# A change to a kernel

A Trainium2 kernel in raw Bass. Each change is traced through the code before it is run; then its result is given, and at the end why.

## The inputs

From the reference program:

~~~python
D_MODEL = 1024
BATCH = 1
SEQ = 256
DEPTH = 1
D_MIX = D_MODEL
NSA_HEADS = 8
NSA_KV_GROUPS = 2
NSA_HEAD_DIM = 64
NSA_HPG = NSA_HEADS // NSA_KV_GROUPS
CMP_BLOCK = 32
CMP_STRIDE = 16
CMP_HIDDEN = 256
SLC_BLOCK = 64
SLC_TOPK = 8
WINDOW = 512
FORCE_SCORE = 1e4
GLA_HEADS = 4
GLA_DK = 64
GLA_DV = 128
GLA_GATE_RANK = 16
GLA_TAU = 16.0
GLA_CHUNK = 64
ROPE_THETA = 500000.0
ROT_DIM = NSA_HEAD_DIM // 4
D_FF = 2816
CONV_W = 3
EPS = 1e-6
Q_BLOCK = 64
NEG = -1e30
NSA_Q_W = NSA_HEADS * NSA_HEAD_DIM
NSA_KV_W = NSA_KV_GROUPS * NSA_HEAD_DIM
GLA_QK_W = GLA_HEADS * GLA_DK
GLA_V_W = GLA_HEADS * GLA_DV
IN_SPLITS = [NSA_Q_W, 6 * NSA_KV_W, 3 * NSA_HEADS, GLA_QK_W, GLA_QK_W, GLA_V_W, GLA_GATE_RANK, GLA_V_W]
D_IN = sum(IN_SPLITS)
GRID_W = 64
D_CONV = 1024
CONV_WIDTH = 3
N_HEADS = 8
N_KV_HEADS = 2
HEAD_DIM = 128
AXIS_DIM = HEAD_DIM // 2
ROPE_THETA_2 = 10000.0
Q_BLOCK_2 = 128
D_Q = N_HEADS * HEAD_DIM
D_KV = N_KV_HEADS * HEAD_DIM
N_GROUPS = 8
EXPERTS_PER_GROUP = 8
def setup_inputs(seed=0):
    out = dict(first_inputs(seed))
    for name, value in second_inputs(seed + 1).items():
        if name != "x":
            out[name + "_2"] = value
    return out
def setup_inputs(seed=0):
    import zlib
    import numpy as np
    out = dict(_drawn_inputs(seed))
    spreads = {}
    factors = {'nsa_q_norm': 3.837,
     'nsa_k_norm': 4.188,
     'cmp_pos_k': 5.382,
     'norm1_g_2': 2.675,
     'q_norm_g_2': 8.0,
     'k_norm_g_2': 8.0,
     'norm2_g_2': 3.097}
    for name, (base, spread) in spreads.items():
        noise = np.random.default_rng([zlib.crc32(name.encode()), seed]).standard_normal(out[name].shape)
        drawn = base * np.exp(spread * noise) if base else spread * noise
        out[name] = __import__('jax').numpy.asarray(drawn.astype(out[name].dtype))
    for name, factor in factors.items():
        out[name] = (out[name] * factor).astype(out[name].dtype)
    return out
~~~

## The kernel

This version passes the check below. Parts that the changes do not touch are left out, as marked.

~~~python
from contextlib import ExitStack
import numpy as np
import concourse.bass as bass
from concourse import mybir
F32 = mybir.dt.float32
I32 = mybir.dt.int32
U32 = mybir.dt.uint32
ALU = mybir.AluOpType
ACT = mybir.ActivationFunctionType
AX = mybir.AxisListType
P = 128
S = 256
D = 1024
KC = D // P
EPS = 1e-6
NEG = -1e30
QH, HD, G = 8, 64, 2
# ... lines 18 to 22 left out
FCH = FF // P
# ... lines 24 to 28 left out
NE, NG, EPG, DE = 64, 8, 8, 512
CAP = 32
ROUNDS = S // CAP
PAIRS = NE // 2
UNITS_PAIR = 6
# ... lines 34 to 42 left out
def shape_constants():
# ... lines 44 to 56 left out
    put("slot_iota", np.broadcast_to(np.arange(CAP) + 1, (P, CAP)))
# ... lines 58 to 78 left out
U_FFN = len(UNITS)
# ... lines 80 to 84 left out
UNIT = {n: i for i, n in enumerate(UNITS)}
RING = 4
RING_SLOT = ([_u % RING for _u in range(U_FFN)] + [2 + _k % 2 for _k in range(FCH // 2)] + [0, 1, 3]
# ... lines 88 to 96 left out
PROD = {n: i for i, (n, _) in enumerate(PRODUCTS)}
BANKS = [(2 * (_i % 2), 2 * (_i % 2) + 1) for _i in range(len(PRODUCTS))]
BANKS[PROD["gout"]] = BANKS[PROD["gv"]]
BANKS[PROD["wout_h1"]] = (3, 4)
def earlier(step):
    return max((s for s in range(step) if BANKS[s] == BANKS[step]), default=None)
def emptied(engine, step, bank):
    flat = "".join(e for _, e in PRODUCTS[:step]) + PRODUCTS[step][1][:bank + 1]
    return flat.count(engine)
def filled(step, bank):
    return 2 * step + bank + 1
# ... lines 108 to 111 left out
SCHEDULE2 += [("turn", 0, 0), ("part", "cb0", 0), ("turn", 1, 0)]
# ... lines 113 to 118 left out
SEVENS = ["gc", "wco", "ga", "wao"]
# ... lines 120 to 126 left out
def two_blocks(nc, t, out):
    with ExitStack() as ctx:
        def sb(name, shape, dt=F32):
            return ctx.enter_context(nc.sbuf_tensor(name, shape, dt))
        def sem(name):
            return ctx.enter_context(nc.semaphore(name))
        ps = ctx.enter_context(nc.psum_tensor("ps", [P, 8, 512], F32))
# ... lines 134 to 145 left out
        moe_hid = sb("moe_hid", [P, DE])
# ... lines 147 to 149 left out
        sel = sb("sel", [P, 2, 2 * CAP])
# ... lines 151 to 159 left out
        def carve(flat):
            at = [0]
            def take(*shape):
                n = int(np.prod(shape))
                v = flat[:, at[0]:at[0] + n]
                at[0] += n
                assert at[0] <= flat.shape[1]
                if len(shape) == 2:
                    v = v.rearrange("p (a b) -> p a b", a=shape[0])
                elif len(shape) == 3:
# ... lines 170 to 178 left out
        DENSE_AT = {RING_SLOT[UNIT[n]]: at for n, at in (("wao0", 4), ("wao1", 5), ("wo0", 9), ("wo1", 10))}
        def dense_at(slot):
            return arena[:, DENSE_AT[slot], :]
# ... lines 182 to 245 left out
        def down_at(i):
            place = ((arena[:, 6, :], arena[:, 7, :], flat1[:, 10240:12288], dense_slot("downA"), dense_slot("downB"),
                      dense_slot("downC"))[(0, 0, 1, 1, 2, 3, 3, 4, 4, 5, 5)[i]])
            at = (0, 1, 0, 1, 0, 0, 1, 0, 1, 0, 1)[i] * 2048
            return place[:, at:at + 2048].rearrange("p (a n) -> p a n", a=2)
# ... lines 251 to 258 left out
            return dense_at(RING_SLOT[UNIT[name]])
        MOE_SLOTS = [arena[:, i, :] for i in (0, 1, 2, 4, 5, 6, 7, 9, 10, 8, 3)]
        NSLOT = len(MOE_SLOTS)
        SLOTS_EVEN, SLOTS_ODD = (1, 2, 3, 0, 4, 5), (6, 7, 8, 0, 9, 10)
        def moe_slot(p, k):
            return ((SLOTS_EVEN if p else (0, 1, 2, 3, 4, 5)), SLOTS_ODD)[p % 2][k]
        def moe_turn(p, k):
            at = moe_slot(p, k)
# ... lines 267 to 272 stand in the diff
        cmax = kept(1).bitcast(I32)
        m1 = carve(moe_turned.rearrange("p a b -> p (a b)"))
        lg = m1(2, NG + NE)
        g8, e8 = m1(2, 8), m1(2, 8)
        gi8u, ei8u = m1(2, 8).bitcast(U32), m1(2, 8).bitcast(U32)
# ... lines 278 to 291 left out
        UP, GT, DN, HT = 4, 5, 6, 7
# ... lines 293 to 301 left out
        moe_loaded = [sem(f"moe_loaded{i}") for i in range(NSLOT)]
# ... lines 303 to 318 left out
        TURNED = {n: i + 1 for i, n in enumerate(("prm", "gates", "qk", "hidden", "khat", "kc", "probs"))}
        SQUARED = {n: i + 1 for i, n in enumerate(("k", "q", "gla"))}
        NORMED = {n: i + 1 for i, n in enumerate(("k", "q", "kc", "gla"))}
# ... lines 322 to 325 left out
        gate_logits, gate_abs, gate_log, cum_ready = (sem(n) for n in ("gate_logits", "gate_abs", "gate_log", "cum_ready"))
        exps_ready, gla_qk_ready, khat_ready, khat_rows = (sem(n) for n in ("exps_ready", "gla_qk_ready", "khat_ready", "khat_rows"))
        att_filled, att_masked, ds_filled, ds_taken, states_ready = (sem(n) for n in (
            "att_filled", "att_masked", "ds_filled", "ds_taken", "states_ready"))
        gla_o, gla_taken, gla_on, gla_turned, gla_oT, sil_ready = (sem(n) for n in (
# ... lines 331 to 341 stand in the diff
            "scores2", "nmx_2", "exp2", "scaled2", "turned2", "pT2", "o2", "o2T_ready"))
        seven_filled, seven_copied, seven_sums, w_sums7_ready, x_sums7_ready = (sem(n) for n in (
            "seven_filled", "seven_copied", "seven_sums", "w_sums7_ready", "x_sums7_ready"))
        sig_ready, merged, m_turned, mrg_ready = (sem(n) for n in ("sig_ready", "merged", "m_turned", "mrg_ready"))
# ... lines 346 to 358 stand in the diff
        def w_in_view(w, c0, n):
            return t[w][:, c0:c0 + n].rearrange("(p c) n -> p c n", c=KC)
        def w_nat_view(w, c0, n):
            return t[w][:, c0:c0 + n].rearrange("(c p) n -> p c n", p=P)
        w_down = t["w_down"].rearrange("(a p) n -> p a n", p=P)
        def unit_loads(name, slot):
            full = dense_at(slot).rearrange("p (c n) -> p c n", c=KC)
            if name[:2] == "up":
                k = int(name[2:])
                up = dense_at(slot).rearrange("p (c g n) -> p c g n", c=KC, g=2)
                return [(up[:, :, g, :], w_in_view("w_up", g * FF + k * 256, 256)) for g in range(2)]
            if name[:4] == "down":
                a = {"downA": 10, "downB": 14, "downC": 18}[name]
                return [(dense_at(slot).rearrange("p (a n) -> p a n", a=4), w_down[:, a:a + 4, :])]
# ... lines 373 to 380 left out
            if name in ("cmp1k", "cmp1v"):
                src = t["cmp_w1_k" if name == "cmp1k" else "cmp_w1_v"]
                return [(dense_at(slot).rearrange("p (c n) -> p c n", n=256),
                         src.rearrange("(c p) n -> p c n", p=P))]
# ... lines 385 to 389 left out
            src = {"wout": "w_out", "wco": "w_conv_out_2", "wao": "w_attn_out_2", "wo": "w_o_2"}[name[:-1]]
            return [(full, w_nat_view(src, 512 * m, 512))]
# ... lines 392 to 398 left out
        def _(sp):
            for half in range(2):
                sp.dma_start(h_res[:, half, :], t["x"][half * P:(half + 1) * P, :]).then_inc(x_in, 16)
            def released(u):
                return u + 1
            def static_units(lo, hi):
                for u in range(lo, hi):
                    if slot_before(u) is not None:
                        sp.wait_ge(dense_used, released(slot_before(u)))
                    for dst, src in unit_loads(UNITS[u], RING_SLOT[u]):
                        sp.dma_start(dst, src).then_inc(dense_loaded[RING_SLOT[u]], 16)
            sp.dma_start(consts[:, 0:P], t["consts"][:, 0:P]).then_inc(ident_in, 16)
            static_units(0, 1)
            sp.dma_start(consts[:, P:N_KEPT], t["consts"][:, P:N_KEPT]).then_inc(consts_in, 16)
            sp.dma_start(consts_rest, t["consts"][:, N_KEPT:N_CONST]).then_inc(consts_in, 16)
            static_units(1, U_FFN + 3)
            sp.wait_ge(hT_dve, 12)
            sp.wait_ge(hT_act, 12)
            sp.dma_start(arena[:, 6, :].rearrange("p (a n) -> p a n", a=4), w_down[:, 0:4, :]).then_inc(down_loaded, 16)
            static_units(U_FFN + 3, U_FFN + 4)
            sp.dma_start(arena[:, 7, :].rearrange("p (a n) -> p a n", a=4), w_down[:, 4:8, :]).then_inc(down_loaded, 16)
            static_units(U_FFN + 4, U_FFN + 5)
            sp.dma_start(down_at(4), w_down[:, 8:10, :]).then_inc(down_loaded, 16)
            static_units(U_FFN + 5, U_FFN + 6)
            static_units(UNIT["downA"], UNIT["downB"])
            static_units(U_FFN + 6, U_FFN + 7)
# ... lines 425 to 430 stand in the diff
                return sp.dma_start(MOE_SLOTS[slot].rearrange("p (e n) -> p e n", e=2), src.rearrange("e p n -> p e n"))
            def load_whole(slot, k, expert):
                src = t[("w1", "w1", "w3", "w3", "w2", "w2")[k]][expert, :, :]
                return sp.dma_start(MOE_SLOTS[slot], src.rearrange("o p n -> p (o n)"))
            def moe_wait(pair, k):
                at = moe_slot(pair, k)
# ... lines 437 to 443 stand in the diff
                elif at < 3:
                    sp.wait_ge(attn2_done, 1)
                elif at in (5, 6):
                    sp.wait_ge(m_turned, 4)
                elif at == NSLOT - 1:
                    sp.wait_ge(gathered, 1)
                else:
# ... lines 451 to 457 stand in the diff
                        load = load_whole(moe_slot(pair, k), k, slice(2 * pair + k % 2, 2 * pair + k % 2 + 1))
                    load.then_inc(moe_loaded[moe_slot(pair, k)], 16)
            sp.wait_ge(slots_ready, 1)
            fullest = nc.sync.value_load(cmax[0:1, 0:1], min_val=0, max_val=S)
            sp.wait_ge(scattered, SCATTERED_FIRST)
            with nc.sync.If(fullest > CAP):
                with nc.sync.Fori(0, (ROUNDS - 1) * PAIRS) as i:
                    g = i % PAIRS
                    sp.wait_ge(y_filled, i + PAIRS)
                    for k in range(UNITS_PAIR):
                        load_whole(k, k, bass.ds(g * 2 + k % 2, 1)).then_inc(over_loaded, 16)
            for half in range(2):
                for n, done in ((0, out_dve), (1, out_act)):
                    sp.wait_ge(done, half + 1)
                    sp.dma_start(out[half * P:(half + 1) * P, n * 512:(n + 1) * 512], h[:, half, n * 512:(n + 1) * 512]
                                 ).then_inc(out_done, 16)
            sp.wait_ge(out_done, 64)
        @block.gpsimd
        def _(pool):
# ... lines 477 to 479 left out
            for i, n in enumerate(("attn_norm", "ffn_norm", "norm1_g_2", "norm2_g_2")):
                pool.dma_start(gcol[:, i, :], t[n].rearrange("o (p c) -> p (o c)", c=KC)).then_inc(gcol_in, 16)
            for dst, src in ((A[0:88, :], cw[0:88, :]), (A[88:104, :], t["pe_k"].rearrange("(a b) n -> a (b n)", b=2)),
# ... lines 483 to 489 left out
                pool.dma_start(dst, src).then_inc(rows_in, 16)
            pool.dma_start(wgate2[0:16, :], t["gla_w_gate2"]).then_inc(small_in, 16)
            for i, n in enumerate(("cmp_w2_k", "cmp_w2_v")):
# ... lines 493 to 508 left out
        def _(pe):
            mm = nc.tensor.matmul
            turn = nc.tensor.transpose
            def slot_view(u):
                return dense_at(RING_SLOT[u]).rearrange("p (c n) -> p c n", c=KC)
            def norm_turn(k, src, half):
                view = src.rearrange("p a (n c) -> p a c n", c=KC)
                pe.wait_ge(xn_ready, 2 * k + half + 1)
                for c in range(KC):
                    last = turn(norm_bank(k, c, half), view[:, half, c, :], ident)
# ... lines 519 to 523 left out
            def wait_bank(step, bank):
                prior = earlier(step)
                if prior is not None:
                    eng = PRODUCTS[prior][1][bank]
                    pe.wait_ge(emptied_sem[eng], emptied(eng, prior, bank))
# ... lines 529 to 533 left out
            def part(name, xT, rows, q):
                u, step = UNIT[name], PROD[name]
# ... lines 536 to 539 left out
                at = BANKS[step][bank]
                if q % 2 == 0:
                    wait_bank(step, bank)
                if q == 1:
                    release_last()
                if rows:
                    for c in range(4 * (q % 2), 4 * (q % 2) + 4):
                        last = mm(ps[:, at, :], xT[:, c, bank * P:(bank + 1) * P], w[:, c, :],
                                  start=(c == 0), stop=(c == KC - 1))
                else:
                    o = ps[:, at, (q % 2) * S:(q % 2 + 1) * S]
                    for c in range(KC):
                        last = mm(o, w[:, c, q * P:(q + 1) * P], xT[:, c, :], start=(c == 0), stop=(c == KC - 1))
                if q % 2 == 1:
                    last.then_inc(bank_filled, 1)
                if q == 3:
                    unreleased.append(step)
            pe.wait_ge(zeroed, 5)
            zeros = attT.rearrange("p a b -> p (a b)")
            for _ in range(4):
                mm(ps[:, 7, :], zeros[:, 0:P], zeros[:, 0:512], start=True, stop=True)
# ... lines 561 to 566 left out
            for i in range(2):
                for c in range(KC):
                    last = mm(ps[:, 0, i * S:(i + 1) * S], w[:, c, i * P:(i + 1) * P], hT[:, c, :],
                              start=(c == 0), stop=(c == KC - 1))
            last.then_inc(bank_filled, 1)
            for c in range(KC):
                r0 = 64 * (c % 2)
                last = mm(ps[r0:r0 + 40, 1, 0:S], w[:, c, 256:296], hT[:, c, :], start=(c < 2), stop=(c >= KC - 2),
# ... lines 575 to 579 left out
            turn(ps[:, 7, 0:122], prm_rows[0:122, 0, :], ident[0:122, 0:122])
            turn(ps[:, 7, 128:249], prm_rows[0:121, 1, :], ident[0:121, 0:121]).then_inc(tile_turned, 1)
# ... lines 582 to 584 left out
            for half in range(2):
                last = turn(ps[:, 6, half * 64:half * 64 + 40], gg[0:40, half * P:(half + 1) * P], ident[0:40, 0:40])
# ... lines 587 to 589 left out
            for c in range(2):
                last = mm(ps[:, 7, c * S:(c + 1) * S], wgate2[0:16, c * P:(c + 1) * P], gg[0:16, :],
# ... lines 592 to 601 left out
            for j in range(4):
                for half in range(2):
                    turn(ps[:, 4 + j // 2, (j % 2) * S + half * P:(j % 2) * S + (half + 1) * P],
                         zq[:, half, j * P:(j + 1) * P], ident)
            for br in range(2):
                for half in range(2):
                    last = turn(ps[:, 6, br * S + half * P:br * S + (half + 1) * P],
# ... lines 609 to 617 left out
            for c in range(16):
                for i in range(2):
                    windows = kk[:, i, :, :].rearrange("p a b -> p (a b)")[:, 2 * c:2 * c + CMP_STRIDE * (CMP_ROWS - 1) + 1:CMP_STRIDE]
                    last = mm(ps[64 * i:64 * i + CMP_ROWS, 7, 0:256], windows, w1_cmp[i][:, c, :],
# ... lines 622 to 626 left out
            def scores_of1(k):
# ... lines 628 to 630 left out
                for lo, keys, at in ((0, P, 0), (P, S, P)):
                    for g in range(G):
                        r = slice(HD * g, HD * g + HD)
                        last = mm(ps[:, 4 + g, at:at + keys], qT[r, j, lo:lo + P], kT[r, br, 0:keys],
                                  start=True, stop=True)
                last.then_inc(scores1, 1)
            def turn_of1(k):
# ... lines 638 to 641 left out
                for g in range(G):
                    for blk in range(3):
                        last = turn(ps[:, 6 + g, blk * P:(blk + 1) * P], s_buf[:, k % 2, g, blk * P:(blk + 1) * P], ident)
                last.then_inc(turned1, 1)
            def out_of1(k):
# ... lines 647 to 651 left out
                at = (j % 2) * S
                for kb in range(2):
                    for g in range(G):
                        r, vcol = slice(HD * g, HD * g + HD), br * 256 + P + g * HD
                        last = mm(ps[r, 2, at + kb * P:at + S], zkv[:, kb, vcol:vcol + HD],
                                  pT[:, k % 2, g, kb * S:kb * P + S], start=(br == 0 and kb == 0), stop=False,
                                  skip_group_check=True)
                if br == 1:
                    r = slice(64 * (j % 2), 64 * (j % 2) + 64)
                    last = mm(ps[:, 2, at:at + S], vblk[r, :], pcT[r, j // 2, :], start=False, stop=True,
                              skip_group_check=True)
                last.then_inc(o1, 1)
            def gla_att(e):
                for n in range(4):
                    hh, half = e + 2 * (n // 2), n % 2
                    r0 = GDK * e
                    last = mm(ps[:, 3, n * P:(n + 1) * P], kt[r0:r0 + GDK, hh // 2, half * P:(half + 1) * P],
# ... lines 669 to 699 left out
            def wout(half, n, gla, between=None):
                w = slot_view(UNIT[f"wout{n}"])
                at = BANKS[PROD[f"wout_h{half}"]][n]
# ... lines 703 to 744 left out
            turn(ps[:, 7, 256:256 + NCMP], ckv[0:NCMP, 0:P], ident[0:NCMP, 0:NCMP]).then_inc(tile_turned, 1)
# ... lines 746 to 824 left out
            def ffn_up(s, loaded, k):
                slot = RING_SLOT[U_FFN + s]
                up = dense_at(slot).rearrange("p (c g n) -> p c g n", c=KC, g=2)
                pe.wait_ge(dense_loaded[slot], loaded)
                for a in range(2):
                    pe.wait_ge(ff_read_act, 2 * (2 * k + a) + 1)
                    pe.wait_ge(ff_read_dve, 2 * (2 * k + a) + 1)
# ... lines 832 to 835 left out
                    last.then_inc(ff_filled, 1)
                    if a == 0:
                        pe.wait_ge(ff_filled, 2 * k)
# ... lines 839 to 841 left out
            def first_up(a, half):
                up = dense_at(RING_SLOT[u0]).rearrange("p (c g n) -> p c g n", c=KC, g=2)
                for g in range(2):
                    for c in range(KC):
                        last = mm(ps[:, a, g * S + half * P:g * S + (half + 1) * P], up[:, c, g, a * P:(a + 1) * P],
                                  hT[:, c, half * P:(half + 1) * P], start=(c == 0), stop=(c == KC - 1))
                if half:
                    last.then_inc(ff_filled, 1)
# ... lines 850 to 862 left out
            def wait_down(i):
# ... lines 864 to 869 left out
                if i == 0:
                    pe.wait_ge(ff_act, 2 * NPAIR - 1)
                if i == NPAIR - 1:
                    pe.wait_ge(ff_act, 2 * NPAIR + 1)
# ... lines 874 to 906 left out
            for n, i in enumerate((5, 6, 7, 8, 9, 10, 0, 1, 2, 3, 4)):
                if n == 5:
                    norm_turn(2, xn2, 0)
                last = mm(ps[:, 1, :], act_all[:, 2 * i + 1, P:S], down_at(i)[:, 0, 512:1024],
# ... lines 911 to 914 left out
            def scores_of(k):
                if k == 0:
                    pe.wait_ge(q2T_dve, 2)
                elif k == 1:
# ... lines 919 to 921 left out
                for half in range(2):
                    last = mm(ps[:, 4 + k % 2, half * S:(half + 1) * S], q2T[:, k, half * P:(half + 1) * P],
                              k2T[:, k // 4, :], start=True, stop=True)
                last.then_inc(scores2, 1)
            def attend(k):
                if 1 <= k <= H2:
# ... lines 928 to 931 left out
                    for kb in range(2):
                        for half in range(2):
                            last = turn(ps[:, 6, kb * S + half * P:kb * S + (half + 1) * P],
                                        p2[:, i % 2, half * S + kb * P:half * S + (kb + 1) * P], ident)
                    last.then_inc(turned2, 1)
                if k >= 2:
# ... lines 938 to 941 left out
                    for kb in range(2):
                        last = mm(ps[:, 7, (i % 2) * S:(i % 2 + 1) * S], v2[:, kb, (i // 4) * P:(i // 4 + 1) * P],
# ... lines 944 to 949 left out
            for kind, a, q in SCHEDULE2:
# ... lines 951 to 962 left out
                elif kind == "turn":
# ... lines 964 to 967 left out
                    for bank, heads in TURNS2[a]:
                        for n, hh in enumerate(heads):
                            for half in range(2):
                                last = turn(ps[:, bank, n * S + half * P:n * S + (half + 1) * P],
# ... lines 972 to 977 left out
            def seven(g, x, release):
                name = SEVENS[g]
                u0, u1 = UNIT[name + "0"], UNIT[name + "1"]
                w0, w1 = slot_view(u0), slot_view(u1)
# ... lines 982 to 984 left out
                for n, product in enumerate(ORDER7):
# ... lines 986 to 999 left out
                    for c in range(4):
                        lhs = {1: x[:, c, 0:P], 2: x[:, 4 + c, 0:P], 4: x[:, 4 + c, P:S], 5: sums[:, 0, c, :],
                               6: sums[:, 0, c, :], 3: sums[:, 0, c, :], 7: sums[:, 1, c, :]}[product]
                        rhs = {1: w0[:, c, :], 2: w0[:, 4 + c, :], 3: w1[:, 4 + c, :], 4: w1[:, c, :],
                               5: w_sum_a[:, c, :], 6: w_sum_a[:, c, :], 7: w_sum_b[:, c, :]}[product]
                        last = mm(bank7(g, product), lhs, rhs, start=(c == 0 and product not in (2, 3)), stop=(c == 3),
# ... lines 1006 to 1021 left out
            def turn_m(half, n):
                pe.wait_ge(merged, 5 + [(1, 1), (0, 0), (0, 1), (1, 0)].index((half, n)))
                for c in range(4):
                    last = turn(ps[:, M_BANK[half, n], c * P:(c + 1) * P],
# ... lines 1026 to 1030 left out
            pe.wait_ge(cbz_ready, 4)
# ... lines 1032 to 1036 left out
            def wo(half, n):
                u, step = UNIT[f"wo{n}"], PROD[f"wo_h{half}"]
                if not half:
                    pe.wait_ge(dense_loaded[RING_SLOT[u]], dense_loads(u))
                for c in range(KC):
# ... lines 1042 to 1045 left out
                    last = mm(ps[:, BANKS[step][n], :], mrg[:, c, half * P:(half + 1) * P], slot_view(u)[:, c, :],
                              start=(c == 0), stop=(c == KC - 1))
                last.then_inc(bank_filled, 1)
            def turn_h(half, n, banks):
                pe.wait_ge(bank_emptied_dve, emptied("D", PROD[f"wo_h{half}"], n))
                for c in range(4):
                    last = turn(ps[:, banks[c // 2], c * P:(c + 1) * P], h_res[:, half, (4 * n + c) * P:(4 * n + c + 1) * P], ident)
                last.then_inc(h_turned, 1)
            def logits(half, n):
# ... lines 1055 to 1060 left out
                for c in range(4 * n, 4 * n + 4):
                    last = mm(ps[:, 6 - half, 0:NG + NE], hT[:, c, half * P:(half + 1) * P], router_w[:, c, :],
# ... lines 1063 to 1083 left out
            mm(ps[:, 6, 0:NE], before, assign[:, 0, :], start=True, stop=True).then_inc(ranks_ready, 1)
            logits(1, 1)
            hview = h.rearrange("p a (c n) -> p a c n", c=KC)
            def gather_pair():
                for c in range(KC):
                    for half in range(2):
                        last = mm(ps[:, GT, c * 2 * CAP:(c + 1) * 2 * CAP], hview[:, half, c, :], sel[:, half, :],
                                  start=(half == 0), stop=(half == 1))
                last.then_inc(gathered, 1)
            def gather_first(half):
                for c in range(KC):
                    last = mm(ps[:, 2 + c // 4, (c % 4) * 2 * CAP:(c % 4 + 1) * 2 * CAP], hview[:, half, c, :], sel[:, half, :],
# ... lines 1096 to 1098 left out
            def expert_up(x, units, halved, half, done):
                for c in range(4 * half, 4 * half + 4):
                    for k in range(4):
                        w, at = (units[2 * half + k // 2], (k % 2) * 2048 + (c % 4) * DE) if halved else (units[k], c * DE)
                        last = mm(ps[k * CAP:(k + 1) * CAP, UP, :], x[:, c, (k % 2) * CAP:(k % 2 + 1) * CAP],
                                  w[:, at:at + DE], start=(c == 0), stop=(c == KC - 1))
                last.then_inc(done, 1)
            def turn_pair(done):
                for half in range(2):
                    turn(ps[:, HT, 256 + half * P:256 + (half + 1) * P], selw[:, half, :, :].rearrange("p k s -> p (k s)"),
                         ident)
                rows = hid.rearrange("p (n m) -> p m n", m=4)
                for m in range(4):
                    last = turn(ps[:, HT, m * 64:(m + 1) * 64], rows[:, m, :], ident[0:64, 0:64])
                last.then_inc(done, 1)
            def expert_down(a, units, halved, half, done):
                for m in range(2 * half, 2 * half + 2):
                    for k in range(4):
                        w, at = (units[4 + half], (k % 2) * 2048 + (m % 2) * D) if halved else (units[4 + k % 2], m * D)
                        at += (k // 2) * 512
                        last = mm(ps[k * CAP:(k + 1) * CAP, DN, :], a[:, m * 64 + (k % 2) * CAP:m * 64 + (k % 2 + 1) * CAP],
                                  w[:, at:at + 512], start=(m == 0), stop=(m == 3))
                last.then_inc(done, 1)
            def scatter(sT, done, by_half=False):
                for half in range(2):
                    for n in range(2):
                        rows = slice(64 * n, 64 * n + 64)
                        last = mm(ps[:, 2 * half + n, :], sT[rows, half * P:(half + 1) * P], moe_y[rows, :],
                                  start=False, stop=False, skip_group_check=True)
# ... lines 1128 to 1134 stand in the diff
            mm(ps[:, 7, 0:NE], ones, assign[:, 0, :], start=True, stop=False)
            mm(ps[:, 0, :], ident, h_res[:, 0, 0:512], start=True, stop=False, skip_group_check=True)
            pe.wait_ge(assigned, 2)
            mm(ps[:, 7, 0:NE], before, assign[:, 1, :], start=False, stop=True).then_inc(ranks_ready, 1)
            mm(ps[:, 6, NE:2 * NE], ones, assign[:, 0, :], start=True, stop=False)
            mm(ps[:, 6, NE:2 * NE], ones, assign[:, 1, :], start=False, stop=True).then_inc(ranks_ready, 1)
            mm(ps[:, 1, :], ident, h_res[:, 0, 512:1024], start=True, stop=False, skip_group_check=True)
# ... lines 1142 to 1151 stand in the diff
                        pe.wait_ge(hid_ready, p)
                    if not half:
                        pe.wait_ge(xg_ready, p + 2)
                    expert_up(xg, units, halved, half, (up_half, up_filled)[half])
                    if p and half == (p < PAIRS - 1):
                        pe.wait_ge(y_ready, p)
                        scatter(selwT, scattered)
                if p == 0:
                    for n in range(2):
                        rows = h[:, 1, :].rearrange("p (c n) -> p n c", c=KC)[:, n * 64:(n + 1) * 64, :]
                        mm(ps[:, 2 + n, :], ident, rows, start=True, stop=False, skip_group_check=True)
                    pe.wait_ge(slots_ready, 1)
                if p + 1 < PAIRS:
                    pe.wait_ge(sel_ready, p + 3)
                    pe.wait_ge(xg_ready, p + 2)
                    gather_pair()
                pe.wait_ge(selw_ready, p + 1)
# ... lines 1169 to 1171 left out
                for half in range(2):
                    for k in (4 + half,) if halved else range(4, 4 if half else 6):
                        wait_unit(p, k)
                    expert_down(aT, units, halved, half, (down_half, y_filled)[half])
            def pair_turn(p, i):
# ... lines 1177 to 1183 stand in the diff
                pe.wait_ge(xg_ready, i * 2 + (p + 2))
                expert_up(xg, units, False, 0, up_half)
                expert_up(xg, units, False, 1, up_filled)
                pe.wait_ge(y_ready, i * 2 + p)
                scatter(selwT, scattered)
                pe.wait_ge(sel_ready, i * 2 + (p + 3))
                gather_pair()
                pe.wait_ge(selw_ready, i * 2 + (p + 1))
                pe.wait_ge(hid_ready, i * 2 + (p + 1))
                turn_pair(hid_turned)
                pe.wait_ge(aT_ready, i * 2 + (p + 1))
                loaded(4)
                loaded(5)
                expert_down(aT, units, False, 0, down_half)
                expert_down(aT, units, False, 1, y_filled)
            pair_step(0)
            with nc.tensor.Fori(0, len(LOOPED) // 2) as i:
                pair_turn(1, i)
                pair_turn(2, i)
            pair_step(PAIRS - 1)
            pe.wait_ge(y_ready, PAIRS)
            scatter(selwT, scattered, by_half=True)
            fullest = nc.tensor.value_load(cmax[0:1, 0:1], min_val=0, max_val=S)
            with nc.tensor.If(fullest > CAP):
                with nc.tensor.Fori(0, (ROUNDS - 1) * PAIRS) as i:
                    pe.wait_ge(sel_ready, i + SEL_FIRST + 1)
                    gather_pair()
                    pe.wait_ge(over_loaded, i * 96 + 96)
                    pe.wait_ge(xg_ready, i + PAIRS + 2)
                    expert_up(xg, MOE_SLOTS, False, 0, up_half)
                    expert_up(xg, MOE_SLOTS, False, 1, up_filled)
# ... lines 1215 to 1217 left out
                    expert_down(aT, MOE_SLOTS, False, 0, down_half)
                    expert_down(aT, MOE_SLOTS, False, 1, y_filled)
# ... lines 1220 to 1222 left out
        def _(dve):
# ... lines 1224 to 1254 left out
            def filled_bank(name, bank):
                step = PROD[name]
                dve.wait_ge(bank_filled, filled(step, bank))
                return ps[:, BANKS[step][bank], :]
# ... lines 1259 to 1438 left out
            w3 = wtc.rearrange("p (a j g) -> p a j g", a=2, j=4)
# ... lines 1440 to 1505 left out
            def ffn_part(k, s, a):
                dve.wait_ge(ff_read_act, 2 * (2 * k + a) + 9)
                for g in range(2):
                    u = ps[:, 2 * s + a, g * S:(g + 1) * S]
                    w0, w1 = taps(2 * k + a + g * FCH)
# ... lines 1511 to 1514 left out
                    v.scalar_tensor_tensor(yy[:, 2:S], u[:, 0:S - 2], w0, yy[:, 2:S], ALU.mult, ALU.add
                                           ).then_inc(ff_read_dve, 1)
                dve.wait_ge(ff_silu, 2 * k + a + 1)
                dve.wait_ge(ff_read_dve, 2 * (2 * k + a) + 9)
                v.tensor_tensor(act_all[:, bass.ds(2 * k + a, 1), :].rearrange("p o s -> p (o s)"), sil_g[:, a, :],
                                conv_y[:, a, 1, :], ALU.mult).then_inc(ff_act, 1)
            dve.sem_inc(ff_act, 1)
            dve.sem_inc(ff_read_dve, 7)
# ... lines 1523 to 1533 left out
            def sum_rows(lo, hi):
                dve.wait_ge(ff_act, 2 * hi + 1)
# ... lines 1536 to 1542 left out
            def sum_weights(i):
# ... lines 1544 to 1548 left out
                if i == 1:
                    dve.wait_ge(ff_filled, 2 * NPAIR)
# ... lines 1551 to 1622 left out
            def empty2(name, bank):
# ... lines 1624 to 1632 left out
                elif name[:2] == "cx":
                    dve.wait_ge(bank_emptied_act, emptied("A", PROD["cc%d" % m], bank))
                    if m == 1:
                        dve.wait_ge(conv_mid, 1)
                    v.tensor_tensor(u_s[:, lo:lo + 2, :], two, cc_s[:, lo:lo + 2, :], ALU.mult
                                    ).then_inc(bank_emptied_dve, 1)
                elif name[:2] == "cb":
                    if bank == 0:
                        dve.wait_ge(conv_mid, m + 1)
# ... lines 1642 to 1651 left out
                    if bank == 1:
                        dve.wait_ge(bank_emptied_dve, emptied("D", PROD[name], 1))
                        v.memset(tail[:, 5:6], 0.0).then_inc(cbz_ready, 2)
# ... lines 1655 to 1658 left out
            def columns7(g):
                w0, w1 = (dense_at(RING_SLOT[UNIT[SEVENS[g] + n]]).rearrange("p (c n) -> p c n", c=KC) for n in "01")
# ... lines 1661 to 1859 left out
            v.tensor_tensor(xg[:, 4:8, :], ps[:, 3, 0:256].rearrange("p (c s) -> p c s", c=4),
                            gcol[:, 3, 4:8].unsqueeze(2).to_broadcast([P, 4, 2 * CAP]), ALU.mult).then_inc(xg_ready, 1)
# ... lines 1862 to 1871 left out
            for p in range(PAIRS):
# ... lines 1873 to 1877 left out
                v.tensor_tensor(hid, silu, ps[64:128, UP, :], ALU.mult).then_inc(hid_ready, 1)
# ... lines 1879 to 1882 left out
            with nc.vector.If(fullest > CAP):
                dve.wait_ge(scattered, SCATTERED_FIRST)
                with nc.vector.Fori(0, (ROUNDS - 1)) as r:
                    v.tensor_scalar(slot, slot, -float(CAP), None, ALU.add).then_inc(over_slot, 1)
                    dve.wait_ge(over_slot, r + 1)
                    v.memset(tail[:, 9:10], 0.0)
                    with nc.vector.Fori(0, PAIRS) as g:
# ... lines 1890 to 1893 left out
                        v.tensor_tensor(xg, ps[:, GT, :].rearrange("p (c s) -> p c s", c=KC),
                                        gcol[:, 3, :].unsqueeze(2).to_broadcast([P, KC, 64]), ALU.mult).then_inc(xg_ready, 1)
                        dve.wait_ge(silu_ready, i + PAIRS + 1)
                        dve.wait_ge(selw_ready, i + PAIRS + 1)
                        v.tensor_tensor(hid, silu, ps[64:128, UP, :], ALU.mult).then_inc(hid_ready, 1)
# ... lines 1899 to 1908 left out
        def _(act):
# ... lines 1910 to 1933 left out
            def filled_bank(name, bank):
                step = PROD[name]
                act.wait_ge(bank_filled, filled(step, bank))
# ... lines 1937 to 1994 left out
            def take_out(j):
                act.wait_ge(o1, 2 * j + 2)
                r0, at = HD * (j % 2), (j % 2) * S
# ... lines 1998 to 2055 left out
            def ffn_step(k, s):
                for a in range(2):
                    act.wait_ge(ff_filled, 2 * k + a + 1)
                    act.wait_ge(ff_act, 2 * k + 1)
                    for g in range(2):
                        c = 2 * k + a + g * FCH
                        a_(conv_y[:, a, g, :], ps[:, 2 * s + a, g * S:(g + 1) * S], ACT.Identity,
                           scale=prm[:, 1, bass.ds(c, 1)], bias=prm[:, 1, bass.ds(c + 44, 1)]
                           ).then_inc(ff_read_act, 1)
                    act.wait_ge(ff_read_dve, 2 * (2 * k + a) + 8)
                    a_(sil_g[:, a, :], conv_y[:, a, 0, :], ACT.Silu).then_inc(ff_silu, 1)
            act.sem_inc(ff_read_act, 7)
# ... lines 2068 to 2094 left out
            for kind, a, q in SCHEDULE2:
                if kind == "part":
# ... lines 2097 to 2105 left out
                    if a[:2] == "cx" and q == 3:
                        m = int(a[-1])
                        act.wait_ge(bank_emptied_dve, emptied("D", PROD[a], 1))
                        if m == 1:
                            act.wait_ge(cbz_ready, 2)
# ... lines 2111 to 2113 left out
                        last.then_inc(conv_mid, 1)
# ... lines 2115 to 2176 left out
            def take_pair(p, bank, n):
# ... lines 2178 to 2180 left out
                last.then_inc(xg_ready, 1)
# ... lines 2182 to 2184 left out
            for p in range(PAIRS):
                act.wait_ge(up_filled, p + 1)
                a_(silu, ps[0:64, UP, :], ACT.Silu).then_inc(silu_ready, 1)
                if p + 1 < PAIRS:
                    take_pair(p + 1, GT, KC)
            with nc.scalar.If(fullest > CAP):
                with nc.scalar.Fori(0, (ROUNDS - 1) * PAIRS) as i:
                    act.wait_ge(up_filled, i + PAIRS + 1)
                    a_(silu, ps[0:64, UP, :], ACT.Silu).then_inc(silu_ready, 1)
# ... lines 2194 to 2222 left out
~~~

## The check

Each version is built for the chip and then run in the instruction-level simulator with its race detector on. The run must end, and the outputs must be finite and agree with the reference within bounds. A version can fail by a data race, a semaphore race, a deadlock, NaN or inf, wrong values, a read of memory that it has not written, or a refusal by the build. The simulator fills memory that was never written with NaN and refuses most reads of bytes that still belong to an earlier tile.

## Change 1, to the kernel above

~~~diff
--- before.py
+++ after.py
@@ -267,6 +267,8 @@
             return sum(moe_slot(q, j) == at for q in range(p + 1) for j in range(UNITS_PAIR))
         HALVED = (0, PAIRS - 1)
         LOOPED = range(1, PAIRS - 1)
+        def moe_count(slot, turn):
+            return 16 * turn + ((48 if turn == 1 else 64) if slot == 0 else 16 if slot < 4 else 0)
         xg = hT[:, :, 0:2 * CAP]
         kept = carve(route)
         slot, wmat = kept(2, NE), kept(2, NE)
@@ -331,11 +333,11 @@
             "gla_o", "gla_taken", "gla_on", "gla_turned", "gla_oT", "sil_ready"))
         scores1, masked1, exp1, scaled1, turned1, pT_act, pT_dve, o1, oT1 = (sem(n) for n in (
             "scores1", "masked1", "exp1", "scaled1", "turned1", "pT_act", "pT_dve", "o1", "oT1"))
-        ff_filled, ff_read_act, ff_read_dve, ff_gated, ff_silu, ff_act = (sem(n) for n in (
-            "ff_filled", "ff_read_act", "ff_read_dve", "ff_gated", "ff_silu", "ff_act"))
+        ff_filled, ff_read_act, ff_read_dve, ff_silu, ff_act = (sem(n) for n in (
+            "ff_filled", "ff_read_act", "ff_read_dve", "ff_silu", "ff_act"))
         ff_down, ffn_chain, down_loaded = sem("ff_down"), sem("ffn_chain"), sem("down_loaded")
         x_sums, w_sums, w_sums_used = sem("x_sums"), sem("w_sums"), sem("w_sums_used")
-        cc_ready, conv_in, conv_mid, cbz_ready = (sem(n) for n in ("cc_ready", "conv_in", "conv_mid", "cbz_ready"))
+        conv_mid, cbz_ready = sem("conv_mid"), sem("cbz_ready")
         sq2_ready, ms2_ready, rms2_ready, roped2, turned_q2, q2T_dve, q2T_act = (sem(n) for n in (
             "sq2_ready", "ms2_ready", "rms2_ready", "roped2", "turned_q2", "q2T_dve", "q2T_act"))
         scores2, nmx_2, exp2, scaled2, turned2, pT2, o2, o2T_ready = (sem(n) for n in (
@@ -346,13 +348,14 @@
         h_turned, h_moved = sem("h_turned"), sem("h_moved")
         logits_ready, top_diff, grp_exp, top_exp = (sem(n) for n in ("logits_ready", "top_diff", "grp_exp", "top_exp"))
         assigned, ranks_ready, slots_ready = sem("assigned"), sem("ranks_ready"), sem("slots_ready")
-        acc_ready, sel_ready, selw_ready = sem("acc_ready"), sem("sel_ready"), sem("selw_ready")
+        sel_ready, selw_ready = sem("sel_ready"), sem("selw_ready")
         gathered, xg_ready = sem("gathered"), sem("xg_ready")
         up_half, down_half = sem("up_half"), sem("down_half")
         up_filled, silu_ready, hid_ready, hid_turned, aT_ready = (sem(n) for n in (
             "up_filled", "silu_ready", "hid_ready", "hid_turned", "aT_ready"))
         y_filled, y_ready, scattered = sem("y_filled"), sem("y_ready"), sem("scattered")
         over_slot, over_loaded = sem("over_slot"), sem("over_loaded")
+        quarter_used = sem("quarter_used")
         SEL_FIRST, SCATTERED_FIRST = PAIRS + 1, PAIRS + 1
         out_dve, out_act = sem("out_dve"), sem("out_act")
         block = ctx.enter_context(nc.Block())
@@ -425,6 +428,17 @@
             static_units(UNIT["downB"], UNIT["downC"])
             static_units(U_FFN + 7, UNIT["downA"])
             static_units(UNIT["downC"], len(UNITS))
+            def load_quarter(slot, k):
+                for n, name in enumerate(("w1", "w3")):
+                    src = t[name][0:2, :, k * 2 * DE:(k + 1) * 2 * DE]
+                    if k == 0:
+                        for c in range(2):
+                            at = (4 * c + 2 * n) * DE
+                            sp.dma_start(slot[:, at:at + 2 * DE].rearrange("p (e n) -> p e n", e=2),
+                                         src[:, :, c * DE:(c + 1) * DE].rearrange("e p n -> p e n")).then_inc(moe_loaded[k], 16)
+                    else:
+                        sp.dma_start(slot[:, n * 4 * DE:(n + 1) * 4 * DE].rearrange("p (e n) -> p e n", e=2),
+                                     src.rearrange("e p n -> p e n")).then_inc(moe_loaded[k], 16)
             def load_half(slot, pair, k):
                 lo = (0, 0, 2048, 2048, 0, 2048)[k]
                 src = t[("w1", "w3", "w1", "w3", "w2", "w2")[k]][2 * pair:2 * pair + 2, :, lo:lo + 2048]
@@ -437,7 +451,9 @@
                 if moe_turn(pair, k) > 1:
                     prior, j = next((q, j) for q in (pair, pair - 1, pair - 2) for j in range(UNITS_PAIR)
                                     if (q, j) != (pair, k) and moe_slot(q, j) == at)
-                    if prior in HALVED:
+                    if prior == 0 and j < 3:
+                        sp.wait_ge(quarter_used, (2, 3, 4)[j])
+                    elif prior in HALVED:
                         sp.wait_ge((up_half, up_half, up_filled, up_filled, down_half, y_filled)[j], prior + 1)
                     else:
                         sp.wait_ge((up_filled, up_filled, up_filled, up_filled, y_filled, y_filled)[j], prior + 1)
@@ -451,7 +467,16 @@
                     sp.wait_ge(dense_used, released(UNIT[{3: "wao0", 4: "wao1", 7: "wo0", 8: "wo1", 9: "wo1"}[at]]))
             for pair in range(PAIRS):
                 for k in (0, 1, 2, 4, 5, 3) if pair in (1, 2) else range(UNITS_PAIR):
+                    if (pair, k) == (1, 3):
+                        sp.wait_ge(quarter_used, 1)
+                        sp.dma_start(MOE_SLOTS[0][:, 0:2048], t["w3"][3, :, 0:2048]).then_inc(moe_loaded[0], 16)
+                        moe_wait(1, 3)
+                        sp.dma_start(MOE_SLOTS[0][:, 2048:4096], t["w3"][3, :, 2048:4096]).then_inc(moe_loaded[0], 16)
+                        continue
                     moe_wait(pair, k)
+                    if pair == 0 and k < 4:
+                        load_quarter(MOE_SLOTS[k], k)
+                        continue
                     if pair in HALVED:
                         load = load_half(moe_slot(pair, k), pair, k)
                     else:
@@ -1128,7 +1153,7 @@
                     if half or by_half:
                         last.then_inc(done, 1)
             def wait_unit(p, k):
-                pe.wait_ge(moe_loaded[moe_slot(p, k)], 16 * moe_turn(p, k))
+                pe.wait_ge(moe_loaded[moe_slot(p, k)], moe_count(moe_slot(p, k), moe_turn(p, k)))
             pe.wait_ge(sel_ready, 1)
             pe.wait_ge(h_moved, 2)
             gather_first(0)
@@ -1142,10 +1167,25 @@
             pe.wait_ge(sel_ready, 2)
             pe.wait_ge(h_moved, 4)
             gather_first(1)
+            def first_up():
+                for c in range(KC):
+                    if c % 2 == 0:
+                        wait_unit(0, c // 2)
+                    w = MOE_SLOTS[c // 2]
+                    for k in range(4):
+                        at = ((c % 2) * 4 + k if c < 2 else k * 2 + c % 2) * DE
+                        last = mm(ps[k * CAP:(k + 1) * CAP, UP, :], xg[:, c, (k % 2) * CAP:(k % 2 + 1) * CAP],
+                                  w[:, at:at + DE], start=(c == 0), stop=(c == KC - 1))
+                    if c in (0, 1, 3, 5):
+                        last.then_inc(quarter_used, 1)
+                last.then_inc(up_filled, 1)
             def pair_step(p):
                 units = [MOE_SLOTS[moe_slot(p, k)] for k in range(UNITS_PAIR)]
                 halved = p in HALVED
-                for half in range(2):
+                if p == 0:
+                    pe.wait_ge(xg_ready, 2)
+                    first_up()
+                for half in range(2 if p else 0):
                     for k in (2 * half, 2 * half + 1) if halved else range(0 if half else 4):
                         wait_unit(p, k)
                     if p and not half:
@@ -1177,7 +1217,7 @@
                 units = [MOE_SLOTS[moe_slot(p, k)] for k in range(UNITS_PAIR)]
                 def loaded(k):
                     step = moe_turn(p + 2, k) - moe_turn(p, k)
-                    pe.wait_ge(moe_loaded[moe_slot(p, k)], i * (16 * step) + 16 * moe_turn(p, k))
+                    pe.wait_ge(moe_loaded[moe_slot(p, k)], i * (16 * step) + moe_count(moe_slot(p, k), moe_turn(p, k)))
                 for k in range(4):
                     loaded(k)
                 pe.wait_ge(hid_ready, i * 2 + p)
~~~

### Trace

1. The hunks in order.
 - New helper `moe_count(slot, turn)`, which gives target values for `moe_loaded`.
 - Semaphores `ff_gated`, `cc_ready`, `conv_in` and `acc_ready` are dropped; `quarter_used` is added.
 - SP: `load_quarter` fills MOE slots 0 to 3 for pair 0.
 - SP: `moe_wait` uses `quarter_used` when `prior == 0 and j < 3`.
 - SP: unit (1, 3) is loaded in two DMAs into slot 0; pair 0 with k < 4 goes through `load_quarter`.
 - PE: `wait_unit` and `loaded` use `moe_count`.
 - PE: a new `first_up()` writes PSUM bank UP = 4 for pair 0, and `pair_step(0)` skips the `expert_up` loop.

2. Slots. For pair 0, `moe_slot(0, k)` is k. Pair 1 uses `SLOTS_ODD` (6, 7, 8, 0, 9, 10) and pair 2 uses `SLOTS_EVEN` (1, 2, 3, 0, 4, 5), after which they alternate. Slot 0 is used by every pair, so its turn is p + 1. Slots 1 to 3 are used by the even pairs.

3. Do the counts match the increments?
 - Slot 0, pair 0: `load_quarter` with k == 0 issues 2 names × 2 chunks = 4 DMAs, 64. `moe_count(0, 1)` = 16 + 48 = 64.
 - Slot 0, pair 1: two DMAs, running total 96. `moe_count(0, 2)` = 32 + 64 = 96.
 - Slot 0, pair 2: total 112, and 48 + 64 = 112.
 - Slots 1 to 3, pair 0: two DMAs, 32, and 16 + 16 = 32. Pair 2 brings 48, and 32 + 16 = 48.
 - Slots 4 to 10 keep 16 per turn.

4. Loop form. In `pair_turn(1, i)` with k = 3, step is 4 − 2 = 2, so the target is 32i + 96. At i = 1 (pair 3) that is 128, and the real total is 112 + 16 = 128. At i = 14 (pair 29) it is 544; turn 30 gives 480 + 64 = 544. For `pair_turn(2, i)` slot 0 wants 32i + 112, and slot 1 wants 16i + 48; at i = 1 (pair 4) slot 1 has received 64. For pair 31, `wait_unit` wants 512 + 64 = 576, and the sum is 64 + 32 + 30 × 16 = 576. Every target is reached exactly.

5. Can different increments meet one of these waits? The DMA chapter of the Trainium skill warns that DMAs sharing a semaphore can fill an intermediate count. Here the 64 is the full sum of all slot 0 loads issued so far. The next slot 0 DMA comes only after `sp.wait_ge(quarter_used, 1)`, which PE raises after passing 64. The two halves of unit (1, 3) are both needed for 96. Pair 2's load of slot 0 waits for `up_filled` at 2, which PE raises after the 96 wait. For slots 1 to 3, the 32 is again the full sum, and their next loads wait for `quarter_used` 3, 4 and `up_filled` 1. No ambiguous value is waited on.

6. Weight layout for quarters 1 to 3. `src` covers columns k·1024 to (k+1)·1024 of both experts, which are chunks c = 2k and 2k + 1. Destination: name n at n·2048, expert e at +e·1024, chunk at +(c % 2)·512. `first_up` reads `(k * 2 + c % 2) * DE` with its k = 2n + e: n·2048 + e·1024 + (c % 2)·512. For c = 7, k = 3 that is 3584 to 4096, inside the 4096-wide slot.

7. Layout for quarter 0. `at = (4 * c + 2 * n) * DE`, expert e one DE further. The read is `((c % 2) * 4 + k) * DE` = (4c + 2n + e)·DE. Chunk 0 thus occupies 0:2048 and chunk 1 occupies 2048:4096.

8. Does the arithmetic remain that of the old step? The old form had k // 2 selecting w1 or w3 and k % 2 the expert, output rows k·CAP, left operand `x[:, c, (k % 2) * CAP:...]`, start at c == 0 and stop at c == 7. `first_up` has the same operands. Its four groups lie in the four quadrants of bank 4, and the PSUM chapter of the Trainium skill says zero regions are per bank × quadrant, so interleaving them by k clears nothing of another group.

9. Slot reuse. PE raises `quarter_used` at c = 0, 1, 3, 5, giving 1, 2, 3, 4.
 - First half of (1, 3), bytes of columns 0:2048: needs value 1, after the c = 0 matmuls, the only readers of those columns.
 - Second half: `moe_wait(1, 3)` finds prior (0, 0), waits for 2, after c = 1.
 - Pair 2, k = 0, slot 1: prior (0, 1), waits for 3, after c = 2 and 3.
 - Pair 2, k = 1, slot 2: prior (0, 2), waits for 4, after c = 4 and 5.
 - Pair 2, k = 2, slot 3: prior (0, 3), the HALVED branch, `up_filled` ≥ 1, after c = 7.
 The increment sits on the last matmul of each group. The TensorE chapter of the Trainium skill says matmuls complete in program order, so that covers the earlier k as well.

10. Which data goes into slot 0 for pair 1? `load_whole` with k = 3 took w3 of expert 2·1 + 1 = 3. The new lines take `t["w3"][3, :, 0:2048]` and 2048:4096, both [128, 2048], to the matching columns.

11. Removed code: pair 0 no longer raises `up_half`. Who waits on it? In the printed lines only the tuple in `moe_wait`, for j of 0 or 1 with prior in HALVED. Prior 0 with j < 3 now branches earlier, and pair 31 is nobody's prior. So the lost increment starves no printed wait. `up_filled` still rises once for pair 0, so ACT's `up_filled, p + 1` is met.

12. Deadlock? SP order: pair 0 units 0 to 5, then pair 1 units 0, 1, 2, 4, 5, then the wait for `quarter_used`. Unit (1, 5) in slot 10 waits for `gathered` 1, printed just as before and raised before pair 0's experts. PE's `first_up` needs only slots 0 to 3, issued before any of those. No cycle appears.

13. Old data in slots and bank 4. Pair 0 still calls `moe_wait(pair, k)` before `load_quarter`, so the releases by `attn2_done` and `dense_used` stay. `pe.wait_ge(xg_ready, 2)` stays ahead of the first write to bank 4. Waiting for slots 1 to 3 later removes no order known to protect that bank.

14. Names. `first_up` already exists as `first_up(a, half)` for the FFN in the same function. Its calls run while the FFN is emitted, long before the second `def` rebinds the name, so they see the old body. The dropped semaphore names occur in no printed line; the omitted lines cannot be checked.

15. Weighing: no fault was found. The riskiest access is the early write of half of slot 0 while PE still reads its other half; `sp.wait_ge(quarter_used, 1)` together with the chunk-major layout of quarter 0 closes it. The remaining risk is an unseen use of `up_half` or a dropped name. The expectation is a pass.

Verdict before the run: it passes the check (chance of passing: 90 in 100).

### Result

The version passed the check.

## Why change 1 passed

A near version failed with a semaphore race:

~~~text
SemaphoreRace: PE (I-2272) waits for semaphore $250 quarter_in >= 64, which can be met by SP (I-158) (incremented it to 16), SP (I-159) (incremented it to 32), SP (I-160) (incremented it to 48), SP (I-161) (incremented it to 64) and also by SP (I-166) (incremented it to 112), SP (I-167) (incremented it to 128), SP (I-169) (incremented it to 144), SP (I-170) (incremented it to 160): on hardware the wait may pass after either.
~~~

From that version to this one (the hunks that bear on the fault; 2 others are left out):

~~~diff
--- before.py
+++ after.py
@@ -265,7 +265,9 @@
         def moe_turn(p, k):
             at = moe_slot(p, k)
-            return sum(moe_slot(q, j) == at for q in range(p + 1) for j in range(UNITS_PAIR)) - (at < 4)
+            return sum(moe_slot(q, j) == at for q in range(p + 1) for j in range(UNITS_PAIR))
         HALVED = (0, PAIRS - 1)
         LOOPED = range(1, PAIRS - 1)
+        def moe_count(slot, turn):
+            return 16 * turn + ((48 if turn == 1 else 64) if slot == 0 else 16 if slot < 4 else 0)
         xg = hT[:, :, 0:2 * CAP]
         kept = carve(route)
@@ -447,5 +449,5 @@
             def moe_wait(pair, k):
                 at = moe_slot(pair, k)
-                if moe_turn(pair, k) + (at < 4) > 1:
+                if moe_turn(pair, k) > 1:
                     prior, j = next((q, j) for q in (pair, pair - 1, pair - 2) for j in range(UNITS_PAIR)
                                     if (q, j) != (pair, k) and moe_slot(q, j) == at)
@@ -468,5 +470,5 @@
                     if (pair, k) == (1, 3):
                         sp.wait_ge(quarter_used, 1)
-                        sp.dma_start(MOE_SLOTS[0][:, 0:2048], t["w3"][3, :, 0:2048]).then_inc(quarter_in, 16)
+                        sp.dma_start(MOE_SLOTS[0][:, 0:2048], t["w3"][3, :, 0:2048]).then_inc(moe_loaded[0], 16)
                         moe_wait(1, 3)
                         sp.dma_start(MOE_SLOTS[0][:, 2048:4096], t["w3"][3, :, 2048:4096]).then_inc(moe_loaded[0], 16)
@@ -1152,8 +1154,5 @@
                         last.then_inc(done, 1)
             def wait_unit(p, k):
-                if p == 0 and k < 4:
-                    pe.wait_ge(quarter_in, 64 + 32 * k)
-                else:
-                    pe.wait_ge(moe_loaded[moe_slot(p, k)], 16 * moe_turn(p, k))
+                pe.wait_ge(moe_loaded[moe_slot(p, k)], moe_count(moe_slot(p, k), moe_turn(p, k)))
             pe.wait_ge(sel_ready, 1)
             pe.wait_ge(h_moved, 2)
@@ -1219,5 +1218,5 @@
                 def loaded(k):
                     step = moe_turn(p + 2, k) - moe_turn(p, k)
-                    pe.wait_ge(moe_loaded[moe_slot(p, k)], i * (16 * step) + 16 * moe_turn(p, k))
+                    pe.wait_ge(moe_loaded[moe_slot(p, k)], i * (16 * step) + moe_count(moe_slot(p, k), moe_turn(p, k)))
                 for k in range(4):
                     loaded(k)
@@ -1239,5 +1238,4 @@
                 expert_down(aT, units, False, 1, y_filled)
             pair_step(0)
-            pe.wait_ge(quarter_in, 160 + 16)
             with nc.tensor.Fori(0, len(LOOPED) // 2) as i:
                 pair_turn(1, i)
~~~

The likeliest break is PE's first wait for the weights of pair 0. `load_quarter` puts ten DMAs in flight, four for quarter 0 and two each for quarters 1 to 3, and PE must know which quarter has landed.

The near version counted all ten on `quarter_in` and waited for `64 + 32 * k`. Its message says that `quarter_in >= 64`, meant for I-158 to I-161, can also be met by I-166, I-167, I-169 and I-170. By count, those are the DMAs of quarters 2 and 3. So PE could read quarter 0 before it arrived.

Here `.then_inc(moe_loaded[k], 16)` gives each slot its own semaphore. `moe_count` asks for the full sum: 64 for slot 0, 32 for slots 1 to 3. Nothing more is added to slot 0's semaphore until `sp.wait_ge(quarter_used, 1)`, which PE raises after its wait for 64. Slots 1 to 3 are reloaded only behind `quarter_used` 3 and 4 and `up_filled` 1.

The deciding rule is the Trainium skill's DMA page: completion is not FIFO per issuing engine, so a wait for only some of several DMAs put in flight together needs a semaphore that the others do not raise, here one per in-flight slot. The message agrees.

The trace in hindsight. The forecast was right. Step 5 decided it: it tests the `moe_loaded` targets 64, 96 and 32 against later increments. Steps 3 and 4 supply the sums, which recount correctly: 64, 96, 112, 128, 544 and 576.



Step 12 relies on left-out lines for `gathered` being "raised before pair 0's experts", since the body of `gather_first` is not fully printed. Step 14 relies on them for where the old `first_up(a, half)` is called, and for unseen uses of the dropped names. The pass settles those doubts, and step 11's about `up_half`, for the paths that the simulator ran. A run on a chip: not run.

To carry over. When a load is split into several DMAs in flight at once, check that each wait for part of the data counts on a semaphore that DMAs outside its count can raise only after the wait has passed or after all the counted increments, and that its target is the full sum of the counted ones.
